# A change to a kernel

A Trainium2 kernel in raw Bass. Each change is traced through the code before it is run; then its result is given, and at the end why.

## The inputs

From the reference program:

~~~python
D_MODEL = 1024
BATCH = 1
SEQ = 256
DEPTH = 1
N_MIXERS = 2
N_ATTN_LAYERS = (DEPTH + N_MIXERS - 1) // N_MIXERS
N_FOURIER_LAYERS = DEPTH // N_MIXERS
N_DIFF_HEADS = 8
DIFF_HEAD_DIM = D_MODEL // N_DIFF_HEADS // 2
DIFF_V_DIM = 2 * DIFF_HEAD_DIM
Q_BLOCK = 128
N_FOURIER_GROUPS = 4
FOURIER_GROUP_DIM = D_MODEL // N_FOURIER_GROUPS
N_EXPERT_GROUPS = 4
EXPERTS_PER_GROUP = 4
N_EXPERTS = N_EXPERT_GROUPS * EXPERTS_PER_GROUP
EXPERT_TOP_K = 2
D_EXPERT = D_MODEL // 2
N_ADA = 6
ADA_INIT_SCALE = 0.5
EPS = 1e-6
N_ATTN_HEADS = 8
ATTN_HEAD_DIM = 64
KV_LATENT = 256
N_IDX_HEADS = 8
IDX_HEAD_DIM = 32
TOPK_MAX = 256
N_RWKV_HEADS = 8
RWKV_HEAD_DIM = 64
DECAY_LORA = 64
AAA_LORA = 64
GATE_LORA = 160
N_GROUPS = 4
EXPERTS_PER_GROUP_2 = 8
N_EXPERTS_2 = N_GROUPS * EXPERTS_PER_GROUP_2
D_EXPERT_2 = 512
TOP_K_EXPERTS = 2
NORM_EPS = 1e-6
GN_EPS = 64e-5
ATTN_W = N_ATTN_HEADS * ATTN_HEAD_DIM
RWKV_W = N_RWKV_HEADS * RWKV_HEAD_DIM
IDX_Q_W = N_IDX_HEADS * IDX_HEAD_DIM
def setup_inputs(seed=0):
    out = dict(first_inputs(seed))
    for name, value in second_inputs(seed + 1).items():
        if name != "x":
            out[name + "_2"] = value
    return out
def setup_inputs(seed=0):
    import zlib
    import numpy as np
    out = dict(_drawn_inputs(seed))
    spreads = {}
    factors = {'norm_mix': 6.666,
     'norm_ffn': 4.158,
     'attn_lam_q1': 3.155,
     'attn_lam_k1': 102.712,
     'attn_lam_q2': 6.639,
     'attn_lam_k2': 8.0,
     'attn_subln': 4.716,
     'router_group_b': 8.0,
     'router_expert_b': 7.964,
     'mix_norm_g_2': 4.313,
     'kv_norm_g_2': 28.621,
     'q_norm_g_2': 30.375,
     'k_norm_g_2': 32.938,
     'rwkv_w2_2': 5.41,
     'rwkv_a0_2': 7.459,
     'rwkv_k_k_2': 200.0,
     'rwkv_k_a_2': 8.0,
     'rwkv_ln_w_2': 200.0,
     'rwkv_ln_b_2': 197.439,
     'moe_norm_g_2': 14.388,
     'router_expert_bias_2': 32.474,
     'rwkv_w0_2': 2.686}
    for name, (base, spread) in spreads.items():
        noise = np.random.default_rng([zlib.crc32(name.encode()), seed]).standard_normal(out[name].shape)
        drawn = base * np.exp(spread * noise) if base else spread * noise
        out[name] = __import__('jax').numpy.asarray(drawn.astype(out[name].dtype))
    for name, factor in factors.items():
        out[name] = (out[name] * factor).astype(out[name].dtype)
    return out
~~~

## The kernel

This version passes the check below. Parts that the changes do not touch are left out, as marked.

~~~python
import math
from contextlib import ExitStack
import numpy as np
import concourse.bass as bass
from concourse import mybir
F32 = mybir.dt.float32
I32 = mybir.dt.int32
ALU = mybir.AluOpType
ACT = mybir.ActivationFunctionType
X = mybir.AxisListType.X
P = 128
S = 256
# ... lines 13 to 27 left out
    at, out = 0, {}
# ... lines 29 to 32 left out
def build(nc, inp, out, debug=None, until=99):
    ctx = ExitStack()
    with ctx:
# ... lines 36 to 38 left out
        def sem(name):
            if name not in sems:
                sems[name] = nc.alloc_semaphore(name)
            return sems[name]
# ... lines 43 to 62 left out
        side = sb("side", 2 * CELL)
# ... lines 64 to 71 left out
        before = sb("before", P)
# ... lines 73 to 79 left out
        small = sb("small", 64)
# ... lines 81 to 89 left out
        ps = [ctx.enter_context(nc.psum_tensor(f"ps{i}", [P, 512], F32)) for i in range(8)]
# ... lines 91 to 119 left out
        lam = small[:, 0:8]
# ... lines 121 to 237 left out
        def load_sqrt(act, col):
            act.activation(small[:, 16 + col:17 + col], ones[:, 0:1], ACT.Sqrt)
        def rms_scalar(act, n, scr, ready):
            for t in range(NT):
                act.wait_ge(sem(ready[0]), ready[1 + t])
                act.activation(scr[:, t * D:(t + 1) * D], x3[:, t, :], ACT.Square,
                               accum_out=small[:, 8 + t:9 + t]).then_inc(sem("ssq"), 1)
            act.wait_ge(sem("ms_done"), n + 1)
            act.activation(small[:, 12:14], small[:, 10:12], ACT.Sqrt).then_inc(sem("root"), 1)
        def rms_vector(v, n, out3, weight=None, name="xn_ready", perm=False):
            v.wait_ge(sem("ssq"), NT * (n + 1))
            v.tensor_scalar(small[:, 10:12], small[:, 8:10], 1.0 / D, EPS, ALU.mult, ALU.add).then_inc(
                sem("ms_done"), 1)
            v.wait_ge(sem("root"), n + 1)
            v_step(v.reciprocal(small[:, 14:16], small[:, 12:14]))
            for t in range(NT):
                if perm:
                    ins = v.tensor_scalar(out3[:, t, :].rearrange("p (c q) -> p c q", c=KC),
                                          x3[:, t, :].rearrange("p (q c) -> p c q", c=KC),
                                          small[:, 14 + t:15 + t], None, ALU.mult)
                elif weight is None:
                    ins = v.tensor_scalar(out3[:, t, :], x3[:, t, :], small[:, 14 + t:15 + t], None, ALU.mult)
                else:
                    ins = v.scalar_tensor_tensor(out3[:, t, :], x3[:, t, :], small[:, 14 + t:15 + t], weight,
# ... lines 262 to 438 left out
        def per_head(at, hs):
            return st_a[:, at:at + U].rearrange("p (t h) -> p t h", t=NT)[:, :, hs]
        def head_root(act, n, hs):
            act.wait_ge(sem("o_ms"), n + 1)
            act.activation(per_head(208, hs), per_head(224, hs), ACT.Sqrt).then_inc(sem("o_root"), 1)
        def norm_heads(v, n, hs):
            v.wait_ge(sem("o_sq"), U if n else U - 2)
            v.tensor_scalar(per_head(224, hs), per_head(128, hs), 1.0 / P, EPS, ALU.mult, ALU.add).then_inc(sem("o_ms"), 1)
            v.wait_ge(sem("o_root"), n + 1)
            v_step(v.reciprocal(per_head(240, hs), per_head(208, hs)))
            og = o_heads.rearrange("p (t h d) -> p t h d", t=NT, d=P)
            for t in range(NT):
                o_, r_ = og[:, t, hs, :], per_head(240, hs)[:, t, :]
# ... lines 452 to 1495 left out
        COUNTED = {
# ... lines 1497 to 1503 left out
            "prep_act": ("tanh", "sgl", "wa_out", "wa_out", "wa_out", "wa_out", "wa_out", "wa_out", "wa_out", "wa_out", "gate_out", "kk_root", "tok_out", "eP", "eN", "ePrev", "tok_out", "tok_out", "tok_out"),
            "prep_vec": ("kk_sq", "logdecay", "logprev", "rk_done", "tilde", "tilde", "tilde", "r_tilde", "bonus_done"),
        }
        def at(event, n=1):
            for names in COUNTED.values():
                if event in names:
                    return [i + 1 for i, x in enumerate(names) if x == event][n - 1]
            raise KeyError(event)
# ... lines 1512 to 1596 left out
        w_idx = small[:, 24:40]
        omm = small[:, 40:55]
# ... lines 1599 to 1985 left out
        v_tk, k_tk, b_tk, a_tk = [toks[:, i, :, :] for i in range(4)]
        tw = side[:, 4096:4352]
        sgl = side[:, 4352:4864].rearrange("p (c s) -> p c s", c=2)
        omka = small[:, 56:60]
# ... lines 1990 to 1992 left out
        if True:
# ... lines 1994 to 1997 left out
            def prepare_tensor(pe):
                p2_ready(pe, LORA)
                pe.wait_ge(sem("prep_act"), at("tanh", 1))
# ... lines 2001 to 2003 left out
                last.then_inc(sem("prep_psum"), 1)
# ... lines 2005 to 2007 left out
                last.then_inc(sem("prep_psum"), 1)
                pe.wait_ge(sem("prep_act"), at("sgl", 1))
# ... lines 2010 to 2015 left out
                last.then_inc(sem("prep_psum"), 1)
# ... lines 2017 to 2019 left out
                last.then_inc(sem("prep_psum"), 1)
                pe.wait_ge(sem("prep_act"), at("wa_out", 8))
# ... lines 2022 to 2025 left out
                    last.then_inc(sem("prep_psum"), 1)
# ... lines 2027 to 2037 left out
                pe.wait_ge(sem("prep_act"), at("kk_root", 1))
                for n in range(2):
                    last = pe.matmul(ps[6 + n][:, :], headones[:, :], t2_[:, n * 512:(n + 1) * 512], start=True, stop=True)
                last.then_inc(sem("prep_psum"), 1)
# ... lines 2042 to 2045 left out
                pe.wait_ge(sem("prep_act"), at("gate_out", 1))
                turn(2, bT_, 4, "b")
                pe.wait_ge(sem("prep_vec"), at("tilde", 3))
                pe.wait_ge(sem("prep_act"), at("tok_out", 1))
                turn(3, aT_, 0, "a")
            def prepare_scalar(act):
                act.wait_ge(sem("mixed_done"), 15)
                act.wait_ge(sem("sa_o"), 16)
                act.activation(tw[0:64, :], mixed[0:64, 12, :], ACT.Tanh).then_inc(sem("prep_act"), 1)
                act.activation(sgl, mixed[:, 13:15, :], ACT.Sigmoid).then_inc(sem("prep_act"), 1)
                act.wait_ge(sem("prep_psum"), at("w_psum", 1))
                for c in range(4):
                    act.activation(ch4(ePrev)[:, c, :], ps[c // 2][:, (c % 2) * S:(c % 2 + 1) * S], ACT.Sigmoid,
                                   bias=colB("rwkv_w0_2", c)).then_inc(sem("prep_act"), 1)
                act.wait_ge(sem("prep_psum"), at("a_psum", 1))
                for c in range(4):
                    act.activation(ch4(aa)[:, c, :], ps[2 + c // 2][:, (c % 2) * S:(c % 2 + 1) * S], ACT.Sigmoid,
                                   bias=colB("rwkv_a0_2", c)).then_inc(sem("prep_act"), 1)
                act.wait_ge(sem("prep_psum"), at("gate_psum", 1))
                for n in range(2):
                    last = act.activation(gg[:, n * 512:(n + 1) * 512], ps[4 + n][:, :], ACT.Copy)
                last.then_inc(sem("prep_act"), 1)
                act.wait_ge(sem("prep_psum"), at("kk_psum", 1))
                for n in range(2):
                    last = act.activation(bonus[:, n * 512:(n + 1) * 512], ps[6 + n][:, :], ACT.Sqrt)
                last.then_inc(sem("prep_act"), 1)
                act.wait_ge(sem("prep_psum"), at("tok_psum", 1))
                def tok(w, banks):
                    act.wait_ge(sem("prep_psum"), at("tok_psum", w + 1))
                    for t in range(NT):
                        last = act.activation(toks[:, w, t, :], ps[banks + t][:, :], ACT.Copy)
                    last.then_inc(sem("prep_act"), 1)
                tok(0, 0)
                act.wait_ge(sem("prep_vec"), at("logdecay", 1))
                act.activation(eP, LL, ACT.Exp).then_inc(sem("prep_act"), 1)
                act.activation(eN, LL, ACT.Exp, scale=-1.0).then_inc(sem("prep_act"), 1)
                act.wait_ge(sem("prep_vec"), at("logprev", 1))
                act.activation(ePrev, ePrev, ACT.Exp).then_inc(sem("prep_act"), 1)
# ... lines 2084 to 2089 left out
                tok(3, 0)
            def prepare_vector(v):
                v_step(v.tensor_scalar(omka, colB("rwkv_k_a_2", 0, 4), -1.0, 1.0, ALU.mult, ALU.add))
                for c in range(4):
                    ins = v.tensor_scalar(ch4(kk)[:, c, :], k_[:, c, :], colB("rwkv_k_k_2", c), None, ALU.mult)
                v_step(ins)
                v.tensor_tensor(t2_, kk, kk, ALU.mult).then_inc(sem("prep_vec"), 1)
                v.wait_ge(sem("prep_act"), at("wa_out", 4))
                v_step(v.tensor_scalar(ePrev, ePrev, -EXPM, None, ALU.mult))
                v.wait_ge(sem("scan_mask"), 1)
                v.tensor_tensor_scan(LL, t1, ePrev, 0.0, ALU.mult, ALU.add).then_inc(sem("prep_vec"), 1)
                v.wait_ge(sem("prep_vec"), at("logdecay", 1))
                v.tensor_tensor(ePrev, LL, ePrev, ALU.subtract).then_inc(sem("prep_vec"), 1)
                v.wait_ge(sem("prep_act"), at("wa_out", 8))
                for c in range(4):
                    ins = v.tensor_scalar(ch4(t1)[:, c, :], ch4(aa)[:, c, :], colB("rwkv_k_a_2", c), omka[:, c:c + 1],
                                          ALU.mult, ALU.add)
                v_step(ins)
                v_step(v.tensor_tensor(k_, k_, ch4(t1), ALU.mult))
                v.wait_ge(sem("prep_act"), at("kk_root", 1))
                v_step(v.tensor_scalar(bonus, bonus, 1e-12, None, ALU.max))
                v_step(v.reciprocal(bonus, bonus))
                v_step(v.tensor_tensor(kk, kk, bonus, ALU.mult))
                for c in range(4):
                    ins = v.scalar_tensor_tensor(ch4(t2_)[:, c, :], k_[:, c, :], colB("rwkv_r_k_2", c), r_[:, c, :],
                                                 ALU.mult, ALU.mult)
                ins.then_inc(sem("prep_vec"), 1)
                v.wait_ge(sem("prep_act"), at("eN", 1))
                v.tensor_tensor(ch4(kT_), k_, ch4(eN), ALU.mult).then_inc(sem("prep_vec"), 1)
                v_step(v.tensor_tensor(t1, kk, aa, ALU.mult))
                v.tensor_tensor(bT_, t1, eN, ALU.mult).then_inc(sem("prep_vec"), 1)
                v.wait_ge(sem("prep_act"), at("ePrev", 1))
                v.scalar_tensor_tensor(aT_, kk, -1.0, ePrev, ALU.mult, ALU.mult).then_inc(sem("prep_vec"), 1)
                v.wait_ge(sem("prep_act"), at("eP", 1))
                v_step(v.tensor_tensor(ch4(rT_), r_, ch4(eP), ALU.mult))
                v.tensor_copy(wC, ch4(eP).rearrange("p c (n i) -> p c n i", i=C)[:, :, :, C - 1]).then_inc(sem("prep_vec"), 1)
                v.wait_ge(sem("prep_psum"), at("bonus_psum", 1))
                for n in range(2):
                    ins = v.tensor_tensor(bonus[:, n * 512:(n + 1) * 512].rearrange("p (c s) -> p c s", c=2),
                                           ps[6 + n][:, :].rearrange("p (c s) -> p c s", c=2), v_[:, 2 * n:2 * n + 2, :], ALU.mult)
                ins.then_inc(sem("prep_vec"), 1)
        rbT = ring[:, 4 * CELL:4 * CELL + 2048].rearrange("p (u n) -> p u n", u=16)
        HT = ring[:, 4 * CELL + 2048:4 * CELL + 3072].rearrange("p (u n) -> p u n", u=8)
        Gs = acc[:, 0:1024].rearrange("p (t h d) -> p t h d", t=NT, h=8)
        Yv = acc[:, 1024:2048].rearrange("p (t h d) -> p t h d", t=NT, h=8)
        y_tok = acc[:, 2048:3072].rearrange("p (t h d) -> p t h d", t=NT, h=8)
        MT = side[:, 4096:6144].rearrange("p (q c d) -> p q c d", q=4, c=NC)
        NN = ring[:, c5:c5 + 2048].rearrange("p (q c d) -> p q c d", q=4, c=NC)
        SS = side[:, 2048:4096].rearrange("p (q c d) -> p q c d", q=4, c=NC)
        W2 = [acc[:, 4096 + i * 1024:4096 + (i + 1) * 1024] for i in range(2)]
        exp_v = [side[:, 6144 + i * 512:6144 + (i + 1) * 512] for i in range(2)]
        exp_g = [ring[:, c5 + 2048 + i * 256:c5 + 2048 + (i + 1) * 256] for i in range(2)]
        AKT = [ring[:, c5 + 2560 + i * 128:c5 + 2560 + (i + 1) * 128] for i in range(2)]
        RKT = [ring[:, c5 + 2816 + i * 128:c5 + 2816 + (i + 1) * 128] for i in range(2)]
        branch_w = [cell(i, 4, 1024) for i in range(2)]
        QA, QTA, QB, QTB, PTA, PTB, OTM, UH = range(8)
        if True:
            def mat(b, i, n=1):
                return W2[b][:, i * P:(i + n) * P]
            def inst(u):
                h, t = 2 * (u // 4) + u % 2, u // 2 % NT
                jo = (h % 2) * 64
                return h, t, slice(jo, jo + 64), h // 2, u % 2
            def recur_sync(sp):
                sp.wait_ge(sem("prep_act"), at("gate_out", 1))
                load_gates(sp, 3)
                for i, name in enumerate(("w_branch_attn_2", "w_branch_rwkv_2")):
                    sp.wait_ge(sem("side_gate"), 2 + 8 * (i + 1))
                    sp.dma_start(branch_w[i], inp[name][0].rearrange("(c p) n -> p c n", p=P)).then_inc(
                        sem(f"branch_loaded{i}"), 16)
            GATE_AFTER = (0, 7, 8)
            def gate_bank(i):
                return ps[(3, 3, 7)[i % 3]][:, P:2 * P]
            def recur_pool(pool):
                pool.wait_ge(sem("prep_act"), at("tok_out", 3))
                cm = chunk_of.unsqueeze(2).broadcast_to((P, 4, 64))
                for u in range(16):
                    h, t, js, q, b = inst(u)
                    if u >= 2:
                        pool.wait_ge(sem("i_maps"), u - 1)
# ... lines 2170 to 2176 stand in the diff
                    if u >= 2:
                        pe.wait_ge(sem("i_end"), u)
                    for i in range(3):
                        for w in (u, u + 1):
                            h, t, js, q, b = inst(w)
                            T = slice(t * P, (t + 1) * P)
                            left = (bT_, kT_, aT_)[i]
                            last = pe.matmul(ps[4 * b + i][:, 0:(S, S, P)[i]], ch4(left)[js, q, T],
                                             tl[js, 0:2, q, T] if i < 2 else ch4(bT_)[js, q, T], start=True, stop=True)
                            if i == 2:
                                last.then_inc(sem("i_prod"), 1)
                def maps(u):
                    pe.wait_ge(sem("i_gh"), 2 * u + 4)
                    pe.wait_ge(sem("i_spread"), u + 2)
                    for i in range(3):
                        for w in (u, u + 1):
                            h, t, js, q, b = inst(w)
                            hs = slice(h * 64, (h + 1) * 64)
                            left = (mat(b, UH)[:, 64:P], b_tk[:, t, hs], k_tk[:, t, hs])[i]
                            right = (exp_v[b][:, 0:S], exp_g[b], exp_v[b][:, S:2 * S])[i]
                            last = pe.matmul(ps[4 * b + 2][js, min(i, 1) * S:(min(i, 1) + 1) * S], left, right,
                                             start=(i < 2), stop=(i != 1))
                            if i == 2:
                                last.then_inc(sem("i_maps"), 1)
                def steps(u):
                    h, t, js, q, b = inst(u)
                    B = 4 * b
                    n = u // 2
                    hs = slice(h * 64, (h + 1) * 64)
                    def squares(k, Q, QT, both=True):
                        pe.wait_ge(sem(f"i_q{b}"), 4 * n + k)
                        last = pe.matmul(ps[B + 2][:, 0:P], mat(b, QT), mat(b, Q), start=True, stop=True)
                        if both:
                            last = pe.matmul(ps[B + 2][:, P:S], mat(b, Q), mat(b, QT), start=True, stop=True)
                        last.then_inc(sem(f"i_sq{b}"), 1)
                    def grow(k, Q, PT):
                        pe.wait_ge(sem(f"i_q{b}"), 4 * n + k)
                        pe.wait_ge(sem(f"i_pt{b}"), 4 * n + k - 1)
                        pe.matmul(ps[B + 1][:, 0:P], mat(b, Q), mat(b, PT), start=True, stop=True).then_inc(sem(f"i_gr{b}"), 1)
                    def level1():
                        squares(1, QA, QTA)
                    def level2():
                        squares(2, QB, QTB)
                        grow(2, QB, PTA)
                    def level3():
                        squares(3, QA, QTA, both=False)
                        grow(3, QA, PTB)
                        pe.wait_ge(sem("side_gate_out"), 2 + 3 * n + (1, 0)[b])
                        pe.matmul(ps[B + 3][:, 0:64], AKT[b], v_tk[:, t, hs], start=True, stop=True)
                        pe.matmul(ps[B + 3][:, 64:128], RKT[b], v_tk[:, t, hs], start=True, stop=True).then_inc(sem(f"i_u{b}"), 1)
                    def level4():
                        grow(4, QB, PTA)
# ... lines 2229 to 2236 stand in the diff
                    def correct():
                        pe.wait_ge(sem(f"i_off{b}"), 2 * n + 2)
                        pe.matmul(ps[B + 1][:, 0:P], mat(b, PTB), mat(b, QA), start=True, stop=True).then_inc(sem("i_sol"), 1)
                    def turned():
                        pe.wait_ge(sem("i_gh"), 2 * u + 1)
                        pe.matmul(ps[B][js, 0:P], mat(b, UH)[:, 64:P], ident[:, :], start=True, stop=True).then_inc(sem("i_sol"), 1)
                        if u % 2:
                            maps(u - 1)
                    return [lambda: None if u % 2 else start_(u), level1, level2, level3, level4, within, across, correct, turned]
                def gate_product(i):
                    m, t = 4 + i // NT, i % NT
                    if i % 8 == 0:
                        p2_ready(pe, GATE0 + m // 4)
                    if i % 3 == 0 and i:
                        pe.wait_ge(sem("side_gate_out"), 2 + i - 1)
                    if i % 3 == 2:
                        pe.wait_ge(sem("i_ud1"), i // 3 + 1)
                    for c in range(KC):
                        last = pe.matmul(gate_bank(i), p2(GATE0 + m // 4)[:, c, (m % 4) * P:(m % 4 + 1) * P],
                                         hT[:, c, t * P:(t + 1) * P], start=(c == 0), stop=(c == KC - 1))
                    last.then_inc(sem("side_gate"), 1)
                pe.wait_ge(sem("prep_vec"), at("r_tilde", 1))
                pe.wait_ge(sem("prep_vec"), at("bonus_done", 1))
                pe.wait_ge(sem("prep_act"), at("tok_out", 4))
                for pair in range(8):
                    for k, (fa, fb) in enumerate(zip(steps(2 * pair), steps(2 * pair + 1))):
                        fa()
                        fb()
                        if k in GATE_AFTER:
                            gate_product(3 * pair + GATE_AFTER.index(k))
            def recur_scalar(act):
                def steps(u):
                    h, t, js, q, b = inst(u)
                    B = 4 * b
                    def sq(n, dst):
                        def f():
                            act.wait_ge(sem(f"i_sq{b}"), 3 * (u // 2) + n)
                            k = 2 if n < 3 else 1
                            act.activation(mat(b, dst, k), ps[B + 2][:, 0:k * P], ACT.Copy).then_inc(sem(f"i_q{b}"), 1)
                        return f
                    def uh():
                        act.wait_ge(sem(f"i_u{b}"), u // 2 + 1)
                        act.activation(mat(b, UH)[:, 0:64], ps[B + 3][:, 0:64], ACT.Copy)
                        act.activation(Yv[:, t, h, :], ps[B + 3][:, 64:P], ACT.Copy).then_inc(sem(f"i_ud{b}"), 1)
                    def off():
                        act.wait_ge(sem(f"i_w{b}"), u // 2 + 1)
                        act.activation(mat(b, QA), ps[B + 2][:, 0:P], ACT.Copy).then_inc(sem(f"i_off{b}"), 1)
                    def turned():
                        act.wait_ge(sem("i_sol"), 4 * (u // 2) + 3 + u % 2)
                        act.activation(HT[js, 2 * q + t, :], ps[B][js, 0:P], ACT.Copy)
                    def nmap():
                        act.wait_ge(sem("i_maps"), u + 1)
                        act.wait_ge(sem("i_mdone"), u + 1)
                        act.activation(NN[js, q, 4 * t:4 * t + 4, :], ps[B + 2][js, S:2 * S].rearrange("p (c d) -> p c d", c=4),
                                       ACT.Copy).then_inc(sem("i_end"), 1)
                    return [sq(1, QB), sq(2, QA), sq(3, QB), uh, off, turned, nmap]
                act.wait_ge(sem("prep_vec"), at("bonus_done", 1))
                for c in range(4):
                    act.activation(ch4(bonus)[:, c, :], ch4(bonus)[:, c, :], ACT.Identity, bias=colB("rwkv_ln_b_2", c))
                def gate_sigmoid(i):
                    m, t = 4 + i // NT, i % NT
                    act.wait_ge(sem("side_gate"), 2 + i + 1)
                    act.activation(gates_sb[:, m // 4, m % 4, t, :], gate_bank(i), ACT.Sigmoid).then_inc(sem("side_gate_out"), 1)
                for pair in range(8):
                    for k, (fa, fb) in enumerate(zip(steps(2 * pair), steps(2 * pair + 1))):
                        if k in (0, 6):
                            gate_sigmoid(3 * pair + k // 6)
                        fa()
                        fb()
                    gate_sigmoid(3 * pair + 2)
            def recur_vector(v):
                def steps(u):
                    h, t, js, q, b = inst(u)
                    B = 4 * b
                    def first():
                        v.wait_ge(sem("i_prod"), u + 1)
                        v.tensor_tensor(mat(b, QTA), ps[B][:, P:S], M_16, ALU.mult)
                        v_step(v.tensor_tensor(mat(b, QA), ps[B + 2][:, 0:P], M_16L, ALU.mult))
                        v.tensor_tensor(mat(b, PTA), mat(b, QTA), ident[:, :], ALU.add).then_inc(sem(f"i_q{b}"), 1)
                    def second():
                        v.wait_ge(sem(f"i_q{b}"), 4 * (u // 2) + 1)
                        v.tensor_tensor(rbT[:, 2 * h + t, :], ps[B][:, 0:P], M_INCL, ALU.mult)
                        v.tensor_tensor(mat(b, OTM), ps[B][:, P:S], M_OFF, ALU.mult)
                        v.tensor_tensor(RKT[b], ps[B + 1][:, 0:P], M_INCL, ALU.mult)
                        v.tensor_tensor(AKT[b], ps[B + 1][:, P:S], M_STRICT, ALU.mult).then_inc(sem(f"i_pt{b}"), 1)
                    def grown(n, src, dst):
                        def f():
                            v.wait_ge(sem(f"i_gr{b}"), 3 * (u // 2) + n)
                            v.tensor_tensor(mat(b, dst), ps[B + 1][:, 0:P], mat(b, src), ALU.add).then_inc(sem(f"i_pt{b}"), 1)
                            v.wait_ge(sem(f"i_pt{b}"), 4 * (u // 2) + n + 1)
                        return f
                    def inner():
                        v.wait_ge(sem(f"i_z{b}"), u // 2 + 1)
                        v.tensor_copy(mat(b, QTA), ps[B][:, 0:P]).then_inc(sem(f"i_off{b}"), 1)
                    def sol():
                        v.wait_ge(sem("i_sol"), 4 * (u // 2) + 1 + u % 2)
                        v.tensor_tensor(mat(b, UH)[:, 64:P], ps[B + 1][:, 64:P], mat(b, QTA)[:, 64:P], ALU.add).then_inc(sem("i_gh"), 1)
                        v_step(v.tensor_tensor(Gs[:, t, h, :], ps[B + 1][:, 0:64], mat(b, QTA)[:, 0:64], ALU.add))
# ... lines 2335 to 2337 left out
                    def maps():
                        v.wait_ge(sem("i_maps"), u + 1)
                        v.tensor_tensor(MT[js, q, 4 * t:4 * t + 4, :], ps[B + 2][js, 0:S].rearrange("p (c d) -> p c d", c=4),
                                        ident[js, js].unsqueeze(1).broadcast_to((64, 4, 64)), ALU.add).then_inc(sem("i_mdone"), 1)
                    return [first, second, grown(1, PTA, PTB), grown(2, PTB, PTA), grown(3, PTA, PTB), inner, sol, maps]
# ... lines 2343 to 2348 left out
        st7 = small[:, 24:40]
# ... lines 2350 to 2634 left out
~~~

## The check

Each version is built for the chip and then run in the instruction-level simulator with its race detector on. The run must end, and the outputs must be finite and agree with the reference within bounds. A version can fail by a data race, a semaphore race, a deadlock, NaN or inf, wrong values, a read of memory that it has not written, or a refusal by the build. The simulator fills memory that was never written with NaN and refuses most reads of bytes that still belong to an earlier tile.

## Change 1, to the kernel above

~~~diff
--- before.py
+++ after.py
@@ -2170,7 +2170,9 @@
                     for i, src in enumerate((b_tk, v_tk)):
                         p_step(pool.tensor_tensor(exp_v[b][:, i * S:(i + 1) * S].rearrange("p (c d) -> p c d", c=4),
                                                   src[:, t, h * 64:(h + 1) * 64].unsqueeze(1).broadcast_to((P, 4, 64)), cm, ALU.mult))
-                    pool.memset(small[:, 60:61], 0.0).then_inc(sem("i_spread"), 1)
+                    if u == 0:
+                        pool.wait_ge(sem("prep_act"), at("tok_out", 4))
+                    pool.tensor_copy(mat(b, UH)[:, 64:P], a_tk[:, t, h * 64:(h + 1) * 64]).then_inc(sem("i_spread"), 1)
                     pool.wait_ge(sem("i_spread"), u + 1)
             def recur_tensor(pe):
                 def start_(u):
@@ -2229,8 +2231,8 @@
                     def within():
                         pe.wait_ge(sem(f"i_pt{b}"), 4 * n + 4)
                         pe.wait_ge(sem(f"i_ud{b}"), n + 1)
-                        pe.matmul(ps[B][:, 0:64], mat(b, PTB), mat(b, UH)[:, 0:64], start=True, stop=True)
-                        pe.matmul(ps[B][:, 64:P], mat(b, PTB), a_tk[:, t, hs], start=True, stop=True).then_inc(sem(f"i_z{b}"), 1)
+                        pe.wait_ge(sem("i_spread"), u + 1)
+                        pe.matmul(ps[B][:, 0:P], mat(b, PTB), mat(b, UH), start=True, stop=True).then_inc(sem(f"i_z{b}"), 1)
                     def across():
                         pe.wait_ge(sem(f"i_off{b}"), 2 * n + 1)
                         pe.matmul(ps[B + 2][:, 0:P], mat(b, OTM), mat(b, QTA), start=True, stop=True).then_inc(sem(f"i_w{b}"), 1)
~~~

### Trace

1. Hunk 1, `recur_pool`: the `memset` of `small[:, 60:61]` goes. At u = 0 Pool waits for `at("tok_out", 4)`, and every trip copies `a_tk[:, t, h*64:(h+1)*64]` into `mat(b, UH)[:, 64:P]`, raising `i_spread`. Hunk 2, `within`: a wait `i_spread >= u + 1` is added. Two 64-column matmuls into `ps[B]` become one of 128 columns over all of `mat(b, UH)`.

2. Shapes and operands. `a_tk` is `toks[:, 3, :, :]`, so the source is [128, 64], and so is `UH[:, 64:P]`. Both are slices of `toks` and `acc`, with no PSUM operand for GpSimd. `mat(b, UH)` is columns 896 to 1023 of `W2[b]`. The new matmul gives [128, 128], 512 bytes per partition, within one bank. The old pair produced [PTB.T@UH0 | PTB.T@a]; the new product has the same columns in the same order. `inner` still copies `ps[B][:, 0:P]` after one `i_z` increment per instance, so its count n + 1 holds.

3. Is `a_tk` complete when Pool copies it? In `prep_act`, `tok_out` sits at positions 13, 17, 18 and 19, so the fourth is 19. `tok(3, 0)` is the last act and writes `toks[:, 3]`. Pool's original wait was 18, covering only three; the added wait is 19. Scalar alone makes these increments in order, so 19 means that last copy is done. Waiting once at u = 0 covers later trips on the same queue.

4. Is the new half of UH there when `within` reads it? u = 0: Pool raises `i_spread` to 1, and PE asks for 1. u = 1: 2 and 2. u = 15: 16 and 16. The other half is from `uh`, under `i_ud{b} >= n + 1`. The increment is on the copy itself. The preceding `exp_v` writes go through `p_step` as before, so `maps` keeps its cover.

5. Does Pool overwrite the previous user of UH? For u = 2 it waits for `i_maps >= 1`; for u = 3, 2; for u = 15, 14. `i_maps` = u - 1 means the third product of instance u - 2 has finished. That instance's `turned` and first `maps` product, which read `UH[:, 64:P]`, were issued earlier on PE, and the Trainium skill's TensorE page states that matmuls complete in program order. Vector's earlier `sol` write is ordered through `i_gh` before those reads. This closes.

6. Can Vector's `sol(u)` clash with Pool's copy for u? `sol` waits for `i_sol` from `correct(u)`, which follows `across` and `within(u)` on PE, and `within` waited for `i_spread`. So copy, then matmul, then overwrite. Later `turned` waits for `i_gh >= 2u + 1` and sees the `sol` value. Scalar's `uh` writes the disjoint columns 0:64.

7. Does the new wait make a cycle? Pair 0 needs Pool u = 0 and 1, neither of which waits for `i_maps`. Their `tok_out` 4 comes from preparation, which never waits for `i_spread`. Pair 1 needs `i_spread` 3 and 4, hence `i_maps` 1 and 2, issued in pair 0's final `turned`. Pair 7 needs 15 and 16, hence `i_maps` 13 and 14 from pair 6. No cycle. Only Pool raises `i_spread`, which its own wait u + 1 follows.

8. The first write to UH is now earlier than before. Formerly W2 was first written after `i_prod`, behind PE's `r_tilde` and `bonus_done` waits. Pool waits only for `prep_act` 19. That implies `tilde` 3, since `turn(3, ...)` waited for it, so the last uses of `kk`, `aa`, `t1` and `eN` on Vector are past. Still possibly running are `rT_` from `r_` and `eP`, `wC`, and the bonus product. Does any of these lie in `acc` 5056:5120 or 6080:6144? Their definitions are left out, so the question stays open; no printed line puts them there.

9. The removed memset: the printed lines show no reader of `small[:, 60:61]`; `omka` is 56:60. The single `start=True` product clears its bank's bits and overwrites, needing no earlier state.

10. Forecast: the riskiest access is Pool's early write of `UH[:, 64:P]`. Its steady-state reuse is closed by `pool.wait_ge(sem("i_maps"), u - 1)`, and its read by the new `i_spread` wait. The remaining danger is an overlay with `eP` or `r_`, which would be a data race. The printed lines favour a pass.

Verdict before the run: it passes the check (chance of passing: 71 in 100).

### Result

The version passed the check. It also gave the right result on a Trainium2 chip.

## Why change 1 passed

A near version failed with a data race:

~~~text
RaceCondition: Single-core race (core 0)
READ(side) without proper synchronization with prior op WRITE(side) which is Activation instruction #312, but this READ is only synchronized with Activation instructions through #311.
Prior Instruction I-5660 : ACT Activation wait:S[prep_psum]>=9 out=[dt.float32@side_set+3072:[[8192, 128], [1, 512]]] in=[dt.float32@ps0_set:[[512, 128], [1, 512]], 0, 1, 0] func=ActivationFunctionType.Copy 
Current Instruction I-2802 :  PL TensorCopy wait:S[p_chain]>=34 out=[dt.float32@acc_set+5056:[[6144, 128], [1, 64]]] in=[dt.float32@side_set+3072:[[8192, 128], [1, 64]]]  update:S[i_spread]++1
~~~

From that version to this one:

~~~diff
--- before.py
+++ after.py
@@ -2171,4 +2171,6 @@
                         p_step(pool.tensor_tensor(exp_v[b][:, i * S:(i + 1) * S].rearrange("p (c d) -> p c d", c=4),
                                                   src[:, t, h * 64:(h + 1) * 64].unsqueeze(1).broadcast_to((P, 4, 64)), cm, ALU.mult))
+                    if u == 0:
+                        pool.wait_ge(sem("prep_act"), at("tok_out", 4))
                     pool.tensor_copy(mat(b, UH)[:, 64:P], a_tk[:, t, h * 64:(h + 1) * 64]).then_inc(sem("i_spread"), 1)
                     pool.wait_ge(sem("i_spread"), u + 1)
~~~

The copy newly makes Pool a reader of `a_tk`, which is `toks[:, 3, :, :]`. Pool's older wait in `recur_pool`, `at("tok_out", 3)`, equals 18 and covers only three of the four token copies; `tok(3, 0)`, the writer of `a_tk`, raises the fourth `tok_out`, 19. The added `pool.wait_ge(sem("prep_act"), at("tok_out", 4))` at u == 0 asks for 19, and Pool's later trips follow it on the same queue.

The near version lacks exactly those two lines. Its message names Pool's `TensorCopy`, reading side+3072 and writing acc+5056, against the ACT write I-5660 to side+3072. Here 3072 is 3 * 1024, the start of `toks[:, 3]`, and 5056 is 4096 + 7 * 128 + 64, the new half of `mat(b, UH)` for b = 0. Pool was ordered through Activation #311 only, one short of #312.

The other new edges hold as well: `within` waits for `i_spread` u + 1, and Pool waits for `i_maps` u - 1 before it overwrites the half used two instances earlier. The rule comes from the code and the message: a read with no drain or barrier between it and its writer needs a wait that shows the writer complete. The near version was not run on a chip as far as is shown.

The trace in hindsight. Step 3 decided it: `tok_out` sits at 13, 17, 18 and 19, the old wait reaches 18, and the added wait reaches 19, the increment after the write of `toks[:, 3]`. The near version's message shows that very gap. Step 8 left open an overlay of the early write at 5056:5120 and 6080:6144 with `eP` or `r_`; the simulator pass settles that for the race detector, and the chip result was also right. Steps 7 and 9 rested on left-out lines for other users of `i_spread` and `small[:, 60:61]`.

To carry over. When a change gives an engine a new read of a buffer that is filled in counted pieces, recount which increment covers that piece and whether the engine's existing wait reaches it.
